# Level-zero handshake and operand-semaphore numbering of the HGRN2 tree recurrence across PE, ACT and DVE

A Trainium2 kernel in raw Bass, reviewed for correctness before it was run.

## The reference

~~~python
import jax, jax.numpy as jnp
from jax import lax
import numpy as np
D_MODEL = 1024
BATCH = 1
SEQ = 256
DEPTH = 2
N_MIXERS = 2
N_ATTN_LAYERS = (DEPTH + 1) // 2
N_HGRN_LAYERS = DEPTH // 2
DILATED_GROUPS = ((128, 1), (512, 4), (2048, 16))
N_GROUPS = len(DILATED_GROUPS)
ATTN_HEADS = 8
ATTN_HEAD_DIM = D_MODEL // ATTN_HEADS
ATTN_WIDTH = ATTN_HEADS * ATTN_HEAD_DIM
NUM_BUCKETS = 32
MAX_DISTANCE = 2048
HGRN_HEADS = 8
HGRN_KDIM = 128
HGRN_VDIM = D_MODEL // HGRN_HEADS
HGRN_FWD = HGRN_HEADS * HGRN_KDIM
HGRN_CHUNK = 64
FFN_HIDDEN = ((8 * D_MODEL // 3 + 255) // 256) * 256
RMS_EPS = 1e-6
kernel_name = "hybrid_dilated_attn_hgrn2_swiglu_adaln"
def rms_norm(x, gain, eps=RMS_EPS):
    xf = x.astype(jnp.float32)
    y = xf * lax.rsqrt(jnp.mean(xf * xf, axis=-1, keepdims=True) + eps)
    return (y * gain.astype(jnp.float32)).astype(x.dtype)
def t5_bucket(dist):
    n = np.asarray(dist, dtype=np.int64)
    max_exact = NUM_BUCKETS // 2
    large = max_exact + (np.log(np.maximum(n, 1) / max_exact)
                         / np.log(MAX_DISTANCE / max_exact)
                         * (NUM_BUCKETS - max_exact)).astype(np.int64)
    large = np.minimum(large, NUM_BUCKETS - 1)
    return np.where(n < max_exact, n, large).astype(np.int32)
def dilated_window_group(q, k, v, bias_j, window, dilation):
    B, S, H, Dh = q.shape
    d = dilation
    blk = window // dilation
    span = d * blk
    s_pad = -(-S // span) * span
    pad = s_pad - S
    if pad:
        padw = ((0, 0), (0, pad), (0, 0), (0, 0))
        q, k, v = jnp.pad(q, padw), jnp.pad(k, padw), jnp.pad(v, padw)
    L = s_pad // d
    nb = L // blk
    def to_sub(t):
        X = t.shape[-1]
        return t.reshape(B, L, d, H, X).transpose(0, 2, 1, 3, 4).reshape(B, d, nb, blk, H, X)
    def from_sub(t):
        X = t.shape[-1]
        return t.reshape(B, d, L, H, X).transpose(0, 2, 1, 3, 4).reshape(B, s_pad, H, X)[:, :S]
    qb, kb, vb = to_sub(q), to_sub(k), to_sub(v)
    def with_prev(t):
        prev = jnp.concatenate([jnp.zeros_like(t[:, :, :1]), t[:, :, :-1]], axis=2)
        return jnp.concatenate([prev, t], axis=3)
    kk, vv = with_prev(kb), with_prev(vb)
    qi = np.arange(blk)[:, None]
    ki = np.arange(2 * blk)[None, :]
    j = blk + qi - ki
    band = (j >= 0) & (j <= blk)
    mask = np.broadcast_to(band, (nb, blk, 2 * blk)).copy()
    mask[0, :, :blk] = False
    mask = jnp.asarray(mask.reshape(1, 1, nb, blk, 1, 2 * blk))
    bias = bias_j[np.clip(j, 0, blk)].transpose(0, 2, 1)
    s = jnp.einsum('brnqhd,brnkhd->brnqhk', qb, kk) * (Dh ** -0.5) + bias
    s = jnp.where(mask, s, -jnp.inf)
    m = jnp.max(s, axis=-1, keepdims=True)
    p = jnp.exp(s - m)
    l = jnp.sum(p, axis=-1, keepdims=True)
    o = jnp.einsum('brnqhk,brnkhd->brnqhd', p, vv) / l
    return from_sub(o), from_sub(m), from_sub(l)
def dilated_attention(h, w_qkv, w_out, q_gain, k_gain, rel_bias):
    B, S, _ = h.shape
    qkv = (h @ w_qkv).astype(jnp.float32).reshape(B, S, N_GROUPS, 3, ATTN_HEADS, ATTN_HEAD_DIM)
    outs, maxes, dens = [], [], []
    for g, (window, dil) in enumerate(DILATED_GROUPS):
        q = rms_norm(qkv[:, :, g, 0], q_gain[g])
        k = rms_norm(qkv[:, :, g, 1], k_gain[g])
        v = qkv[:, :, g, 2]
        steps = window // dil
        bucket = t5_bucket(np.arange(steps + 1) * dil)
        bias_j = rel_bias[bucket, g * ATTN_HEADS:(g + 1) * ATTN_HEADS].astype(jnp.float32)
        o, m, l = dilated_window_group(q, k, v, bias_j, window, dil)
        outs.append(o); maxes.append(m); dens.append(l)
    o = jnp.stack(outs)
    m = jnp.stack(maxes)
    l = jnp.stack(dens)
    wts = l * jnp.exp(m - jnp.max(m, axis=0, keepdims=True))
    out = jnp.sum(wts * o, axis=0) / jnp.sum(wts, axis=0)
    return out.reshape(B, S, ATTN_WIDTH).astype(h.dtype) @ w_out
def hgrn2_mixer(h, w_in, w_out, gnorm_gain, lower_bound):
    B, S, _ = h.shape
    proj = h @ w_in
    q, f, i, g = jnp.split(proj, [HGRN_FWD, 2 * HGRN_FWD, 2 * HGRN_FWD + D_MODEL], axis=-1)
    q = jax.nn.silu(q.astype(jnp.float32))
    lb = lower_bound.astype(jnp.float32)
    fg = lb + (1.0 - lb) * jax.nn.sigmoid(f.astype(jnp.float32))
    logf = jnp.log(fg)
    kin = 1.0 - fg
    nc = S // HGRN_CHUNK
    def chunk(t, dim):
        t = t.reshape(B, S, HGRN_HEADS, dim).transpose(0, 2, 1, 3)
        return jnp.moveaxis(t.reshape(B, HGRN_HEADS, nc, HGRN_CHUNK, dim), 2, 0)
    qc, kc, gc = chunk(q, HGRN_KDIM), chunk(kin, HGRN_KDIM), chunk(logf, HGRN_KDIM)
    vc = chunk(i.astype(jnp.float32), HGRN_VDIM)
    tri = jnp.asarray(np.tril(np.ones((HGRN_CHUNK, HGRN_CHUNK), dtype=bool))[None, None, :, :, None])
    def step(state, xs):
        qq, kq, vq, gq = xs
        G = jnp.cumsum(gq, axis=2)
        diff = G[:, :, :, None, :] - G[:, :, None, :, :]
        decay = jnp.exp(jnp.where(tri, diff, -jnp.inf))
        A = jnp.einsum('bhtk,bhsk,bhtsk->bhts', qq, kq, decay)
        o = jnp.einsum('bhts,bhsv->bhtv', A, vq) + jnp.einsum('bhtk,bhkv->bhtv', qq * jnp.exp(G), state)
        G_last = G[:, :, -1:, :]
        new_state = (jnp.exp(G_last[:, :, 0, :])[..., None] * state
                     + jnp.einsum('bhsk,bhsv->bhkv', kq * jnp.exp(G_last - G), vq))
        return new_state, o
    state0 = jnp.zeros((B, HGRN_HEADS, HGRN_KDIM, HGRN_VDIM), jnp.float32)
    _, o = lax.scan(step, state0, (qc, kc, vc, gc))
    o = jnp.moveaxis(o, 0, 2).reshape(B, HGRN_HEADS, S, HGRN_VDIM).transpose(0, 2, 1, 3)
    o = rms_norm(o, gnorm_gain).reshape(B, S, D_MODEL)
    o = o * jax.nn.silu(g.astype(jnp.float32))
    return o.astype(h.dtype) @ w_out
def swiglu(h, w1, w3, w2):
    return (jax.nn.silu(h @ w1) * (h @ w3)) @ w2
def setup_inputs(seed: int = 0) -> dict:
    key = jax.random.key(seed)
    ks = jax.random.split(key, 20)
    f32 = jnp.float32
    def nrm(k, shape, fan_in, mult=1.0):
        return jax.random.normal(k, shape, f32) * (mult * fan_in ** -0.5)
    def gain(k, shape):
        return 1.0 + 0.05 * jax.random.normal(k, shape, f32)
    return {
        "x": jax.random.normal(ks[0], (BATCH, SEQ, D_MODEL), f32),
        "c": jax.random.normal(ks[1], (BATCH, D_MODEL), f32),
        "rel_bias": 0.5 * jax.random.normal(ks[2], (NUM_BUCKETS, N_GROUPS * ATTN_HEADS), f32),
        "ada_w": nrm(ks[3], (DEPTH, D_MODEL, 6 * D_MODEL), D_MODEL, 0.5),
        "ada_b": 0.02 * jax.random.normal(ks[4], (DEPTH, 6 * D_MODEL), f32),
        "norm_mix": gain(ks[5], (DEPTH, D_MODEL)),
        "norm_ffn": gain(ks[6], (DEPTH, D_MODEL)),
        "attn_w_qkv": nrm(ks[7], (N_ATTN_LAYERS, D_MODEL, N_GROUPS * 3 * ATTN_WIDTH), D_MODEL),
        "attn_w_out": nrm(ks[8], (N_ATTN_LAYERS, ATTN_WIDTH, D_MODEL), ATTN_WIDTH),
        "attn_q_gain": gain(ks[9], (N_ATTN_LAYERS, N_GROUPS, ATTN_HEAD_DIM)),
        "attn_k_gain": gain(ks[10], (N_ATTN_LAYERS, N_GROUPS, ATTN_HEAD_DIM)),
        "hgrn_w_in": nrm(ks[11], (N_HGRN_LAYERS, D_MODEL, 2 * HGRN_FWD + 2 * D_MODEL), D_MODEL),
        "hgrn_w_out": nrm(ks[12], (N_HGRN_LAYERS, D_MODEL, D_MODEL), D_MODEL),
        "hgrn_gnorm": gain(ks[13], (N_HGRN_LAYERS, HGRN_VDIM)),
        "hgrn_lower_bounds": jax.random.normal(ks[14], (DEPTH, HGRN_FWD), f32),
        "ffn_w1": nrm(ks[15], (DEPTH, D_MODEL, FFN_HIDDEN), D_MODEL),
        "ffn_w3": nrm(ks[16], (DEPTH, D_MODEL, FFN_HIDDEN), D_MODEL),
        "ffn_w2": nrm(ks[17], (DEPTH, FFN_HIDDEN, D_MODEL), FFN_HIDDEN),
    }
def reference(x, c, rel_bias, ada_w, ada_b, norm_mix, norm_ffn, attn_w_qkv, attn_w_out,
              attn_q_gain, attn_k_gain, hgrn_w_in, hgrn_w_out, hgrn_gnorm, hgrn_lower_bounds,
              ffn_w1, ffn_w3, ffn_w2):
    p = jax.nn.softmax(hgrn_lower_bounds.astype(jnp.float32), axis=0)
    lbs = jnp.cumsum(p, axis=0) - p[0]
    c_act = jax.nn.silu(c)
    for i in range(DEPTH):
        mod = c_act @ ada_w[i] + ada_b[i]
        sh1, sc1, g1, sh2, sc2, g2 = jnp.split(mod[:, None, :], 6, axis=-1)
        h = rms_norm(x, norm_mix[i]) * (1.0 + sc1) + sh1
        a = i // N_MIXERS
        if i % N_MIXERS == 0:
            y = dilated_attention(h, attn_w_qkv[a], attn_w_out[a], attn_q_gain[a],
                                  attn_k_gain[a], rel_bias)
        else:
            y = hgrn2_mixer(h, hgrn_w_in[a], hgrn_w_out[a], hgrn_gnorm[a], lbs[i])
        x = x + g1 * y
        h = rms_norm(x, norm_ffn[i]) * (1.0 + sc2) + sh2
        x = x + g2 * swiglu(h, ffn_w1[i], ffn_w3[i], ffn_w2[i])
    return x
_drawn_inputs = setup_inputs
def setup_inputs(seed=0):
    import zlib
    import numpy as np
    out = dict(_drawn_inputs(seed))
    spreads = {}
    factors = {'norm_mix': 4.039,
     'attn_q_gain': 8.0,
     'attn_k_gain': 8.0,
     'hgrn_gnorm': 5.375,
     'hgrn_lower_bounds': 3.429,
     'norm_ffn': 3.932}
    for name, (base, spread) in spreads.items():
        noise = np.random.default_rng([zlib.crc32(name.encode()), seed]).standard_normal(out[name].shape)
        drawn = base * np.exp(spread * noise) if base else spread * noise
        out[name] = __import__('jax').numpy.asarray(drawn.astype(out[name].dtype))
    for name, factor in factors.items():
        out[name] = (out[name] * factor).astype(out[name].dtype)
    return out
~~~

## The kernel before

This version read memory that it had not written, or went out of bounds:

~~~text
RuntimeError: Attempt to read data for sbuf tensor small (id: 26) accessed memory that's uninitialized
~~~

Parts that the change does not touch are left out, as marked.

~~~python
from contextlib import ExitStack
import numpy as np
import concourse.bass as bass
from concourse import mybir
ALU = mybir.AluOpType
ACT = mybir.ActivationFunctionType
AX_X = mybir.AxisListType.X
F32 = mybir.dt.float32
F32R = mybir.dt.float32r
I32 = mybir.dt.int32
P = 128
SEQ = 256
D = 1024
KC = D // P
T = SEQ // P
HEADS = 8
GROUPS = ((128, 1), (512, 4), (2048, 16))
NG = len(GROUPS)
BUCKETS = 32
MAX_DISTANCE = 2048
F = ((8 * D // 3 + 255) // 256) * 256
FC = 256
NF = F // FC
EPS = 1e-6
MASKED = -1e30
UNIT = 2048
RAW = 3
SPL = 3
AHEAD = 2
PAIRS = HEADS // 2
QU = 9
ADA_COLS = D
ADA_RING = 2
ADA_BLOCKS = 6 * D // ADA_COLS
LEVELS = 8
M_OUT0 = PAIRS * QU
M_FFN0 = M_OUT0 + 4
M_IN = M_FFN0 + 3 * NF
M_OUT1 = M_IN + 16
M_FFN1 = M_OUT1 + 4
UNITS = M_FFN1 + 3 * NF
# ... lines 42 to 58 left out
def tree_masks():
    s, t = np.meshgrid(np.arange(P), np.arange(P), indexing="ij")
    masks = np.zeros((P, LEVELS, P), np.int32)
    masks[:, 0] = s == t
    for level in range(1, LEVELS):
        h = 1 << (level - 1)
        masks[:, level] = (s // (2 * h) == t // (2 * h)) & (s % (2 * h) < h) & (t % (2 * h) >= h)
    return masks
def hybrid_trunk(nc, a, out):
    TABLE = 2 * P + P - 1
    GH = NG * HEADS
    with ExitStack() as ctx:
        def sb(name, shape, dt=F32):
            return ctx.enter_context(nc.sbuf_tensor(name, shape, dt))
        def sem(name):
            return ctx.enter_context(nc.semaphore(name))
        bank = [ctx.enter_context(nc.psum_tensor(f"bank{i}", [P, 512], F32)) for i in range(8)]
# ... lines 76 to 94 left out
        lbd = sb("lbd", [P, KC])
        small = sb("small", [P, 64])
        eps = sb("eps", [P, 1])
        late_gate = sb("late_gate", [P, D])
# ... lines 99 to 129 left out
        sq = sb("sq", [P, T, 512])
        masks = sb("masks", [P, LEVELS, P], I32)
        def hidT(v, n):
            return v[:, 2 * (n % 2):2 * (n % 2) + 2, :]
        scratch = nc.dram_tensor("bias_rows", (GH, TABLE), F32, kind="Internal").ap()
# ... lines 135 to 137 left out
        names = """x_in rows_in masks_in rel_in tab_out out_done
# ... lines 139 to 147 left out
            yres_t
            r_nat r_tr r_tev r_fg r_k r_ln r_G r_D r_E r_q r_mm r_A r_zero r_o r_oev r_osq r_ored r_oln r_orstd
            r_sg r_on r_otr r_ohi r_olo r_gn""".split()
        s = {n: sem(n) for n in names}
# ... lines 152 to 248 left out
        PURE = PAIRS * QU
# ... lines 250 to 254 left out
        VSTEPS = 45 - M_OUT0
# ... lines 256 to 260 left out
        def _(pe):
# ... lines 262 to 366 left out
                    mm = nc.tensor.matmul(bank[7][:, 0:P], vN[:, pr % 2, kt, c:c + P], probT[:, i * P:(i + 1) * P],
                                          start=i == 0, stop=i == len(todo) - 1)
                mm.then_inc(s["att_pv"], 1)
            def qkv_extra(m):
                pr, j = divmod(m, QU)
                if pr < PAIRS and 3 <= j <= 8:
                    qk_transposes(3 * pr + (j - 3) // 2, (j - 3) % 2)
                if pr >= 1:
                    J = 4 * (pr - 1) + j // 2
                    if j % 2 == 0 and j > 0:
                        att_values(J - 1)
                    if j % 2 == 0 and j < 8:
                        att_scores(J)
                    if j % 2 == 1:
                        att_transposes(J)
            for m in range(PURE):
                qkv_unit(m)
                qkv_extra(m)
                for r in tasks_at(m):
                    reduce_task(r)
            Y = [[bank[0], bank[1]], [bank[2], bank[3]]]
            for v in range(QU):
                if v < 3:
                    if v == 0:
                        pe.wait_ge(s["v_ev"], 2 * PAIRS)
                        pe.wait_ge(s["qk_norm"], 3 * PAIRS)
                    pe.wait_ge(s["ot_ev"], 4 * (v + 1))
                    unit(M_OUT0 + v, oT_hi, oT_lo, 2, 2 * v, 512, Y, v == 0, False)
                qkv_extra(PURE + v)
            pe.wait_ge(s["ot_ev"], 16)
            unit(M_OUT0 + 3, oT_hi, oT_lo, 2, 6, 512, Y, False, True)
            def ffn(f, base):
                q = 2 * f + 1
                pe.wait_ge(s["ada_ev"], 8)
                norm_t(q)
                pe.wait_ge(s["xn_lo"], 4 * (q + 1))
                for r in range(3 * NF):
                    kind, j = ffn_step(r)
                    n = NF * f + j
                    if kind < 2:
                        if kind == 0 and j:
                            pe.wait_ge(s["f_hid"], n)
                        unit(base + r, hT_hi, hT_lo, 4, 4 * kind, 512, [[bank[4]], [bank[5]]], kind == 0, kind == 1)
                    else:
                        pe.wait_ge(s["f_lo"], n + 1)
                        unit(base + r, hidT(oT_hi, n), hidT(oT_lo, n), 2, 0, 512, Y, j == 0, j == NF - 1)
                    jt = 0 if r == 1 else j + 1 if kind == 2 and j < NF - 1 else None
                    if jt is not None:
                        n = NF * f + jt
                        pe.wait_ge(s["f_hid"], n + 1)
                        if n:
                            pe.wait_ge(s["f_lo"], n)
                        for k in range(2):
                            for t in range(T):
                                mm = nc.tensor.transpose(bank[6][:, k * SEQ + t * P:k * SEQ + (t + 1) * P],
                                                         hid[:, t, k * P:(k + 1) * P], ident[:])
                        mm.then_inc(s["f_tr"], 1)
                    if f == 0:
                        for task in tasks_at(M_FFN0 + r):
                            reduce_task(task)
            ffn(0, M_FFN0)
            norm_t(2)
            pe.wait_ge(s["xn_lo"], 12)
            def rec_transposes(c):
                n = {0: 0, 1: 1, 3: 2, 4: 3}[c]
                pe.wait_ge(s["r_nat"], c + 1)
                if n:
                    pe.wait_ge(s["r_tev"], n)
                for h in range(4):
                    for t in range(T):
                        mm = nc.tensor.transpose(bank[6 + h // 2][:, h % 2 * SEQ + t * P:h % 2 * SEQ + (t + 1) * P],
                                                 nat[:, t, h * P:(h + 1) * P], ident[:])
                mm.then_inc(s["r_tr"], 1)
            def rec_level(half, level):
                n = (LEVELS + 1) * half + level
                pe.wait_ge(s["r_q"], n + 1)
                if n:
                    pe.wait_ge(s["r_A"], n)
                if half and level == 0:
                    pe.wait_ge(s["r_oev"], 2)
                if level == 0:
                    q_, k_ = rq, rk
                else:
                    q_ = k_ = rZ[:, level % 2]
                for h in range(4):
                    c = slice(h * P, (h + 1) * P)
                    if level < LEVELS:
                        for t in range(T):
                            tok = slice(h * SEQ + t * P, h * SEQ + (t + 1) * P)
                            mm = nc.tensor.matmul(bank[4 + t][:, c], k_[:, tok], q_[:, tok], start=True, stop=True)
                    else:
                        mm = nc.tensor.matmul(bank[4][:, c], k_[:, h * SEQ:h * SEQ + P],
                                              q_[:, h * SEQ + P:(h + 1) * SEQ], start=True, stop=True)
                mm.then_inc(s["r_mm"], 1)
            def rec_out(half, t):
                pe.wait_ge(s["r_A"], (LEVELS + 1) * (half + 1))
                pe.wait_ge(s["r_nat"], 6 if half else 3)
                for h in range(4):
                    c = slice(h * P, (h + 1) * P)
                    v = slice(half * 512 + h * P, half * 512 + (h + 1) * P)
                    mm = nc.tensor.matmul(bank[4 + t][:, c], Am[:, t, c], rV[:, t, v], start=True, stop=t == 0)
                    if t:
                        mm = nc.tensor.matmul(bank[4 + t][:, c], Am[:, 2, c], rV[:, 0, v], start=False, stop=True)
                mm.then_inc(s["r_o"], 1)
            for c in range(8):
                for j in range(2):
                    if j == 0 and c >= 2:
                        pe.wait_ge(s["r_nat"], c - 1)
                    b = 2 * (c % 2)
                    unit(M_IN + 2 * c + j, hT_hi, hT_lo, 4, 4 * j, 512, [[bank[b]], [bank[b + 1]]], j == 0, j == 1)
                    step = 2 * c + j
                    if step in (2, 4, 8, 10):
                        rec_transposes(step // 2 - 1)
                    for half, level in levels_at(step):
                        rec_level(half, level)
                    if step == 9:
                        for t in range(T):
                            rec_out(0, t)
            for half, level in levels_at(16):
                rec_level(half, level)
            for t in range(T):
                rec_out(1, t)
            for t in range(T):
                pe.wait_ge(s["r_on"], t + 1)
                for g in range(2):
                    n = 2 * t + g
                    if n >= 2:
                        pe.wait_ge(s["r_olo"], n - 1)
                    for h in range(4):
                        mm = nc.tensor.transpose(bank[4 + g][:, h * P:(h + 1) * P],
                                                 rV[:, t, (4 * g + h) * P:(4 * g + h + 1) * P], ident[:])
                    mm.then_inc(s["r_otr"], 1)
            pe.wait_ge(s["r_olo"], 4)
            pe.wait_ge(s["r_nat"], 8)
            for v in range(4):
                unit(M_OUT1 + v, oT_hi, oT_lo, 2, 2 * v, 512, Y, v == 0, v == 3)
            ffn(1, M_FFN1)
        @block.scalar
        def _(act):
            count = {}
            def copy(dst, src):
                return nc.scalar.activation(dst, src, ACT.Copy)
            def round_unit(m):
                if m >= UNITS:
                    return
                act.wait_ge(raw_in[m % RAW], need[m])
                if m >= SPL:
                    act.wait_ge(s["pe_unit"], m - SPL + 1)
                copy(whi[:, m % SPL, :], raw[:, m % RAW, :]).then_inc(s["rounded"], 1)
            def rsqrt(dst, src, ln_sem, out_sem, n, scale):
                nc.scalar.activation(dst, src, ACT.Ln, bias=eps[:, 0:1], scale=scale).then_inc(s[ln_sem], 1)
                act.wait_ge(s[ln_sem], n + 1)
                nc.scalar.activation(dst, dst, ACT.Exp, scale=-0.5).then_inc(s[out_sem], 1)
            def norm_stats(q):
# ... lines 521 to 525 left out
                for t in range(T):
                    if q or t:
                        act.wait_ge(s["xn_ssq"], 2 * q + t)
                    nc.scalar.activation(prob_junk, x[:, t], ACT.Square, accum_out=small[:, t:t + 1]
                                         ).then_inc(s["xn_ssq"], 1)
                act.wait_ge(s["xn_ssq"], 2 * (q + 1))
                rsqrt(small[:, 2:4], small[:, 0:2], "xn_ln", "xn_rstd", q, 1.0 / D)
            def norm_round(q):
                for grp in range(4):
# ... lines 535 to 553 left out
            def qk_rsqrt(n):
                act.wait_ge(s["qk_red"], n + 1)
                if n:
                    act.wait_ge(s["qk_norm"], n)
                rsqrt(small[:, 16:24], small[:, 8:16], "qk_ln", "qk_rstd", n, 1.0 / P)
            def qk_evac(n, which):
                pr, g = divmod(n, 3)
# ... lines 561 to 579 left out
            def att_exp(J):
                w = 768 if J % 2 == 0 else 384
                act.wait_ge(s["att_nm"], J + 1)
                nc.scalar.activation(prob[:, 0:w], prob[:, 0:w], ACT.Exp, bias=small[:, 26:27],
                                     accum_out=small[:, 27:28]).then_inc(s["att_p"], 1)
            def att_evac(J):
                act.wait_ge(s["att_tr"], J + 1)
# ... lines 587 to 598 left out
            def qkv_extra(m):
# ... lines 600 to 609 left out
                if pr >= 1:
                    J = 4 * (pr - 1) + j // 2
# ... lines 612 to 614 left out
                        att_exp(J)
                    if j % 2 == 1:
                        att_evac(J)
            gains = cols[:, GAIN0:GAIN0 + 2 * NG]
            act.wait_ge(s["cols_s"], 2)
            for m in range(PURE):
                round_unit(m + AHEAD)
                qkv_extra(m)
            for v in range(QU):
                if v < 4:
                    round_unit(M_OUT0 + v + AHEAD) if v < 3 else None
                qkv_extra(PURE + v)
            round_unit(M_OUT0 + 3 + AHEAD)
            def ffn(f, base):
                norm_stats(2 * f + 1)
                norm_round(2 * f + 1)
                for r in range(3 * NF):
                    kind, j = ffn_step(r)
                    round_unit(base + r + AHEAD)
                    if kind == 1:
                        n = NF * f + j
                        act.wait_ge(s["pe_unit"], base + r + 1)
                        if n:
                            act.wait_ge(s["f_hid"], n)
                        for t in range(T):
                            i = nc.scalar.activation(sil[:, t], bank[4 + t][:, 0:FC], ACT.Silu)
                        i.then_inc(s["f_sil"], 1)
                    jt = 0 if r == 1 else j + 1 if kind == 2 and j < NF - 1 else None
                    if jt is not None:
                        n = NF * f + jt
                        act.wait_ge(s["f_tr"], n + 1)
                        if n >= 2:
                            act.wait_ge(s["pe_unit"], base_of(n - 2) + 1)
                        copy(hidT(oT_hi, n), bank[6][:].rearrange("p (k t) -> p k t", k=2)).then_inc(s["f_hi"], 1)
            ffn(0, M_FFN0)
            norm_stats(2)
            norm_round(2)
            def rec_exp(half, level):
                n = LEVELS * half + level - 1
                act.wait_ge(s["r_D"], n + 1)
                nc.scalar.activation(rE[:, level % 2], rE[:, level % 2], ACT.Exp).then_inc(s["r_E"], 1)
            def rec_cross(half):
                n = (LEVELS + 1) * half + LEVELS
                act.wait_ge(s["r_mm"], n + 1)
                copy(Am[:, 2], bank[4][:]).then_inc(s["r_A"], 1)
            def rec_out(half):
                act.wait_ge(s["r_o"], 2 * half + 2)
                act.wait_ge(s["r_ored"], 2 * half) if half else None
                for t in range(T):
                    nc.scalar.activation(sq[:, t], bank[4 + t][:], ACT.Square).then_inc(s["r_osq"], 1)
                    copy(rV[:, t, half * 512:(half + 1) * 512], bank[4 + t][:]).then_inc(s["r_oev"], 1)
            for step in range(16):
                c, j = divmod(step, 2)
                round_unit(M_IN + step + AHEAD)
                if j == 1:
                    act.wait_ge(s["pe_unit"], M_IN + step + 1)
                    b = 2 * (c % 2)
                    for t in range(T):
                        src = bank[b + t][:]
                        if c in (2, 5):
                            h = c // 3
                            i = copy(rV[:, t, h * 512:(h + 1) * 512], src)
                        elif c < 6:
                            if c:
                                act.wait_ge(s["r_tr"], {1: 1, 3: 2, 4: 3}[c])
                            i = copy(nat[:, t], src)
                        else:
                            i = nc.scalar.activation(gates[:, t, (c - 6) * 512:(c - 5) * 512], src, ACT.Silu)
                    i.then_inc(s["r_nat"], 1)
                if step == 9:
                    rec_out(0)
                if step in (2, 4, 9, 10):
                    n = {2: 0, 4: 1, 9: 2, 10: 3}[step]
                    act.wait_ge(s["r_tr"], n + 1)
                    if n == 2:
                        act.wait_ge(s["r_q"], LEVELS + 1)
                    if n == 3:
                        act.wait_ge(s["r_mm"], LEVELS + 1)
                    dst = rq if n % 2 == 0 else rk
                    for g in range(2):
                        i = nc.scalar.activation(dst[:, g * 512:(g + 1) * 512], bank[6 + g][:],
                                                 ACT.Silu if n % 2 == 0 else ACT.Sigmoid)
                    i.then_inc(s["r_tev"], 1)
                    if n % 2:
                        act.wait_ge(s["r_fg"], n // 2 + 1)
                        nc.scalar.activation(rG, rE[:, 0], ACT.Ln).then_inc(s["r_ln"], 1)
                for half, level in levels_at(step):
                    if level:
                        rec_exp(half, level)
                    if level == LEVELS:
                        rec_cross(half)
            for half, level in levels_at(16):
                if level:
                    rec_exp(half, level)
                if level == LEVELS:
                    rec_cross(half)
            rec_out(1)
            act.wait_ge(s["r_ored"], 4)
            rsqrt(small[:, 48:64], small[:, 32:48], "r_oln", "r_orstd", 0, 1.0 / P)
            for n in range(4):
                t, g = divmod(n, 2)
                act.wait_ge(s["r_otr"], n + 1)
                act.wait_ge(s["r_gn"], n + 1)
                copy(oT_hi[:, 4 * g:4 * g + 4, t * P:(t + 1) * P], hT4(n)).then_inc(s["r_ohi"], 1)
            for v in range(4):
                round_unit(M_OUT1 + v + AHEAD)
            ffn(1, M_FFN1)
        @block.vector
        def _(dve):
            def fp(v):
                return v.bitcast(F32)
            def split_unit(m):
                if m >= UNITS:
                    return
                dve.wait_ge(s["rounded"], m + 1)
                nc.vector.tensor_tensor(wlo[:, m % SPL, :], raw[:, m % RAW, :], fp(whi[:, m % SPL, :]), ALU.subtract
                                        ).then_inc(s["split"], 1)
            def ada_op(n):
                blk, k = divmod(n, KC)
                dve.wait_ge(ada_in[n % ADA_RING], 16 * (n // ADA_RING + 1))
                if k == 0:
                    dve.wait_ge(s[f"adab_in{blk % 2}"], 16 * (blk // 2 + 1))
                if n:
                    dve.wait_ge(s["ada_used"], n)
                nc.vector.scalar_tensor_tensor(out=acc[:, blk % 2], in0=ada_w[:, n % ADA_RING], scalar=cact[:, k:k + 1],
                                               in1=acc[:, blk % 2], op0=ALU.mult, op1=ALU.add
                                               ).then_inc(s["ada_used"], 1)
            def ada_evac(r, b=7):
                blk, kind, half = TASKS[r]
                layer = blk // ADA_BLOCKS
                dve.wait_ge(s["ada_red"], r + 1)
                src = bank[b][:, 0:KC]
                what = blk % ADA_BLOCKS
                if what in (2, 5):
                    dst = late_gate if (layer, what) == (1, 5) else gate[:, what // 5, :]
                    i = nc.vector.tensor_copy(dst[:, half:half + 512], bank[b][:])
                elif what in (0, 3):
                    i = nc.vector.tensor_copy(mod_b[:, layer, what // 3], src)
                else:
                    i = scale_gain(layer, what // 4, src)
                i.then_inc(s["ada_ev"], 1)
            def scale_gain(layer, sub, src):
                g = cols[:, NORM0 + (2 * sub + layer) * KC:NORM0 + (2 * sub + layer + 1) * KC]
                return nc.vector.scalar_tensor_tensor(out=mod_a[:, layer, sub], in0=src, scalar=1.0, in1=g,
                                                      op0=ALU.add, op1=ALU.mult)
            def norm_scale(q):
                dve.wait_ge(s["xn_rstd"], q + 1)
                for t in range(T):
                    nc.vector.tensor_scalar(xn[:, t], x[:, t], small[:, 2 + t:3 + t], None, ALU.mult
                                            ).then_inc(s["xn_s"], 1)
            def norm_affine(q):
# ... lines 766 to 813 left out
            def qk_reduce(n):
                dve.wait_ge(s["qk_sq"], n + 1)
                if n:
                    dve.wait_ge(s["qk_rstd"], n)
                nc.vector.tensor_reduce(small[:, 8:16], sq[:, :, :].rearrange("p t (h d) -> p (t h) d", d=P), AX_X,
                                        ALU.add).then_inc(s["qk_red"], 1)
            def qk_normalise(n):
# ... lines 821 to 826 left out
                for t in range(T):
                    r = small[:, 16 + 4 * t:20 + 4 * t].rearrange("p (h o) -> p h o", o=1).to_broadcast([P, 4, P])
                    i = nc.vector.tensor_tensor(qkn[:, n % 2, t * 512:(t + 1) * 512].rearrange("p (h d) -> p h d", d=P),
                                                bank[b + t][:].rearrange("p (h d) -> p h d", d=P), r, ALU.mult)
                i.then_inc(s["qk_norm"], 1)
            def att_max(J):
# ... lines 833 to 836 left out
                dve.wait_ge(bias_in[h % 2], 16 * (h // 2 + 1))
                mx = small[:, 24:26]
                if qt:
                    nc.vector.tensor_tensor_reduce(prob[:, 0:512].rearrange("p (g k) -> p g k", g=2),
# ... lines 841 to 845 left out
                    dve.wait_ge(s["att_m"], J + 1)
                    nc.vector.tensor_scalar(small[:, 26:27], mx[:, 0:1], mx[:, 1:2], -1.0, ALU.max, ALU.mult
                                            ).then_inc(s["att_nm"], 1)
                else:
# ... lines 850 to 853 left out
                    dve.wait_ge(s["att_m"], J + 1)
                    nc.vector.tensor_scalar(small[:, 26:27], mx[:, 0:1], -1.0, None, ALU.mult
                                            ).then_inc(s["att_nm"], 1)
            def att_normalise(J):
                w = 768 if J % 2 == 0 else 384
                dve.wait_ge(s["att_p"], J + 1)
                nc.vector.reciprocal(small[:, 28:29], small[:, 27:28]).then_inc(s["att_rs"], 1)
                dve.wait_ge(s["att_rs"], J + 1)
                nc.vector.tensor_scalar(prob[:, 0:w], prob[:, 0:w], small[:, 28:29], None, ALU.mult
                                        ).then_inc(s["att_pn"], 1)
            def att_out(J):
# ... lines 865 to 869 left out
            def qkv_extra(m):
# ... lines 871 to 876 left out
                if pr >= 1:
                    J = 4 * (pr - 1) + j // 2
# ... lines 879 to 895 left out
            split_unit(M_OUT0 + 3 + AHEAD)
            residual(0, M_OUT0 + 3)
            def ffn(f, base):
                q = 2 * f + 1
                norm_scale(q)
                norm_affine(q)
                for r in range(3 * NF):
                    kind, j = ffn_step(r)
                    split_unit(base + r + AHEAD)
                    if kind == 1:
                        n = NF * f + j
                        dve.wait_ge(s["f_sil"], n + 1)
                        if n:
                            dve.wait_ge(s["f_tr"], n)
                        for t in range(T):
                            i = nc.vector.tensor_tensor(hid[:, t], bank[4 + t][:, FC:2 * FC], sil[:, t], ALU.mult)
                        i.then_inc(s["f_hid"], 1)
                    jt = 0 if r == 1 else j + 1 if kind == 2 and j < NF - 1 else None
                    if jt is not None:
                        n = NF * f + jt
                        dve.wait_ge(s["f_hi"], n + 1)
                        nc.vector.tensor_tensor(hidT(oT_lo, n), bank[6][:].rearrange("p (k t) -> p k t", k=2),
                                                fp(hidT(oT_hi, n)), ALU.subtract).then_inc(s["f_lo"], 1)
                    if f == 0:
                        for n in range(3 * r // 2, min(3 * (r + 1) // 2, ADA_BLOCKS * KC)):
                            ada_op(ADA_BLOCKS * KC + n)
                        for task in tasks_at(M_FFN0 + r):
                            ada_evac(task)
                residual(q, base + 3 * NF - 1)
            ffn(0, M_FFN0)
            norm_scale(2)
            norm_affine(2)
            nc.vector.memset(Am, 0.0).then_inc(s["r_zero"], 1)
            dve.wait_ge(s["r_zero"], 1)
            def rec_gates(half):
                dve.wait_ge(s["r_tev"], 2 * half + 2)
                dve.wait_ge(s["lbd_s"], 2)
                for h in range(4):
                    c = 4 * half + h
                    cut = slice(h * SEQ, (h + 1) * SEQ)
                    i = nc.vector.tensor_scalar(rE[:, 0, cut], rk[:, cut], lb[:, 1, c:c + 1], lb[:, 0, c:c + 1],
                                                ALU.mult, ALU.add)
                i.then_inc(s["r_fg"], 1)
                dve.wait_ge(s["r_fg"], half + 1)
                nc.vector.tensor_scalar(rk, rE[:, 0], -1.0, 1.0, ALU.mult, ALU.add).then_inc(s["r_k"], 1)
                dve.wait_ge(s["r_ln"], half + 1)
                for h in range(4):
                    for t in range(T):
                        cut = slice(h * SEQ + t * P, h * SEQ + (t + 1) * P)
                        i = nc.vector.tensor_tensor_scan(rE[:, 1, cut], rG[:, cut], rG[:, cut], 0.0, ALU.add,
                                                         ALU.bypass)
                i.then_inc(s["r_G"], 1)
                dve.wait_ge(s["r_G"], 2 * half + 1)
                nc.vector.tensor_copy(rG, rE[:, 1]).then_inc(s["r_G"], 1)
                dve.wait_ge(s["r_G"], 2 * half + 2)
            def rec_diff(half, level):
                E = rE[:, level % 2]
                if level < LEVELS:
                    h = gh(level)
                    v = lambda y: y.rearrange("p (b two h) -> p b two h", two=2, h=h)
                    G = v(rG)
                    mid = G[:, :, 0, h - 1:h].to_broadcast([P, 1024 // (2 * h), h])
                    nc.vector.tensor_tensor(v(E)[:, :, 0, :], mid, G[:, :, 0, :], ALU.subtract)
                    i = nc.vector.tensor_tensor(v(E)[:, :, 1, :], G[:, :, 1, :], mid, ALU.subtract)
                else:
                    v = lambda y: y.rearrange("p (h t n) -> p h t n", t=2, n=P)
                    G = v(rG)
                    end = G[:, :, 0, P - 1:P].to_broadcast([P, 4, P])
                    nc.vector.tensor_tensor(v(E)[:, :, 0, :], end, G[:, :, 0, :], ALU.subtract)
                    i = nc.vector.tensor_copy(v(E)[:, :, 1, :], G[:, :, 1, :])
                i.then_inc(s["r_D"], 1)
            def rec_scale(half, level):
                n = (LEVELS + 1) * half + level
                if level == 0:
                    dve.wait_ge(s["r_k"], half + 1)
                    nc.vector.tensor_copy(small[:, 30:31], small[:, 30:31]).then_inc(s["r_q"], 1)
                    return
                dve.wait_ge(s["r_E"], LEVELS * half + level)
                if n >= 2:
                    dve.wait_ge(s["r_mm"], n - 1)
                h = gh(level)
                v = lambda y: y.rearrange("p (b two h) -> p b two h", two=2, h=h)
                E = v(rE[:, level % 2])
                Z = v(rZ[:, level % 2])
                nc.vector.tensor_tensor(Z[:, :, 0, :], v(rk)[:, :, 0, :], E[:, :, 0, :], ALU.mult)
                nc.vector.tensor_tensor(Z[:, :, 1, :], v(rq)[:, :, 1, :], E[:, :, 1, :], ALU.mult
                                        ).then_inc(s["r_q"], 1)
            def rec_take(half, level):
                n = (LEVELS + 1) * half + level
                dve.wait_ge(s["r_mm"], n + 1)
                if level == LEVELS:
                    return
                if half and level == 0:
                    dve.wait_ge(s["r_o"], 2)
                for t in range(T):
                    m = masks[:, level, :].rearrange("p (o t) -> p o t", o=1).to_broadcast([P, 4, P])
                    i = nc.vector.copy_predicated(Am[:, t].rearrange("p (h t) -> p h t", h=4), m,
                                                  bank[4 + t][:].rearrange("p (h t) -> p h t", h=4))
                i.then_inc(s["r_A"], 1)
            def rec_norm(half, t):
                n = 2 * half + t
                dve.wait_ge(s["r_osq"], n + 1)
                nc.vector.tensor_reduce(small[:, 32 + 8 * t + 4 * half:36 + 8 * t + 4 * half],
                                        sq[:, t].rearrange("p (h d) -> p h d", d=P), AX_X, ALU.add
                                        ).then_inc(s["r_ored"], 1)
            dve.wait_ge(s["masks_in"], 16)
            for step in range(17):
                if step < 16:
                    split_unit(M_IN + step + AHEAD)
                    if step == 9:
                        for t in range(T):
                            rec_norm(0, t)
                    if step in (4, 10):
                        rec_gates(step // 10)
                        rec_diff(step // 10, 1)
                for half, level in levels_at(step):
                    rec_scale(half, level)
                    if 1 <= level < LEVELS:
                        rec_diff(half, level + 1)
                    rec_take(half, level)
            for t in range(T):
                rec_norm(1, t)
            dve.wait_ge(s["r_orstd"], 1)
            dve.wait_ge(s["r_nat"], 8)
            dve.wait_ge(s["r_oev"], 4)
            for t in range(T):
                v = lambda y: y.rearrange("p (h d) -> p h d", d=P)
                r = small[:, 48 + 8 * t:56 + 8 * t].rearrange("p (h o) -> p h o", o=1).to_broadcast([P, HEADS, P])
                nc.vector.tensor_tensor(v(rV[:, t]), v(rV[:, t]), r, ALU.mult).then_inc(s["r_sg"], 1)
                dve.wait_ge(s["r_sg"], t + 1)
                nc.vector.tensor_tensor(rV[:, t], rV[:, t], gates[:, t], ALU.mult).then_inc(s["r_on"], 1)
            for n in range(4):
                t, g = divmod(n, 2)
                dve.wait_ge(s["r_otr"], n + 1)
                nc.vector.tensor_scalar(hT4(n), bank[4 + g][:].rearrange("p (h t) -> p h t", h=4),
                                        cols[:, GNORM0:GNORM0 + 1], None, ALU.mult).then_inc(s["r_gn"], 1)
                dve.wait_ge(s["r_ohi"], n + 1)
                nc.vector.tensor_tensor(oT_lo[:, 4 * g:4 * g + 4, t * P:(t + 1) * P], hT4(n),
                                        fp(oT_hi[:, 4 * g:4 * g + 4, t * P:(t + 1) * P]), ALU.subtract
                                        ).then_inc(s["r_olo"], 1)
            for v in range(4):
                split_unit(M_OUT1 + v + AHEAD)
            residual(2, M_OUT1 + 3)
            ffn(1, M_FFN1)
ROWS = [("c", 0, 8), ("norm_mix", 8, 16), ("norm_ffn", 24, 16), ("attn_q_gain", 40, 3), ("attn_k_gain", 43, 3),
        ("hgrn_lower_bounds", 46, 16), ("hgrn_gnorm", 62, 1)]
ROW_AP = {"c": "a (k d) -> (a k) d", "norm_mix": "a (k d) -> (a k) d", "norm_ffn": "a (k d) -> (a k) d",
          "attn_q_gain": "a g d -> (a g) d", "attn_k_gain": "a g d -> (a g) d",
          "hgrn_lower_bounds": "a (k d) -> (a k) d", "hgrn_gnorm": "a d -> a d"}
ROW_AP = {k: v for k, v in ROW_AP.items()}
NROWS = 63
NORM0, GAIN0, LB0, GNORM0 = 8, 40, 46, 62
TASKS = [(blk, kind, c0) for blk in range(2 * ADA_BLOCKS)
# ... lines 1049 to 1065 left out
_INS = ["x", "c", "rel_bias", "ada_w", "ada_b", "norm_mix", "norm_ffn", "attn_w_qkv", "attn_w_out", "attn_q_gain",
        "attn_k_gain", "hgrn_w_in", "hgrn_w_out", "hgrn_gnorm", "hgrn_lower_bounds", "ffn_w1", "ffn_w3", "ffn_w2"]
def kernel(**inputs):
# ... lines 1069 to 1076 left out
    for name, v in data.items():
        arrays[f"in_{name}_dram"] = v
        args[name] = nc.dram_tensor(f"in_{name}_dram", v.shape, _mybir.dt.from_np(v.dtype), kind="ExternalInput").ap()
    out = nc.dram_tensor("out_0_dram", (1, SEQ, D), F32, kind="ExternalOutput").ap()
# ... lines 1081 to 1084 left out
~~~

## The change

The recurrence builds its intra-sequence matrix in nine levels per half of the heads. Level zero multiplies `rk` by `rq` directly, while levels one to eight multiply operands that DVE has scaled into `rZ`. The change lets PE start level zero on `r_k`, the signal that `rk` is finished. `r_q` then counts only the eight scaled operands of each half, so the placeholder DVE copy goes away and the waits are renumbered.

~~~diff
--- before.py
+++ after.py
@@ -438,9 +438,12 @@
                                                  nat[:, t, h * P:(h + 1) * P], ident[:])
                 mm.then_inc(s["r_tr"], 1)
             def rec_level(half, level):
                 n = (LEVELS + 1) * half + level
-                pe.wait_ge(s["r_q"], n + 1)
+                if level:
+                    pe.wait_ge(s["r_q"], LEVELS * half + level)
+                else:
+                    pe.wait_ge(s["r_k"], half + 1)
                 if n:
                     pe.wait_ge(s["r_A"], n)
                 if half and level == 0:
                     pe.wait_ge(s["r_oev"], 2)
@@ -686,9 +689,9 @@
                 if step in (2, 4, 9, 10):
                     n = {2: 0, 4: 1, 9: 2, 10: 3}[step]
                     act.wait_ge(s["r_tr"], n + 1)
                     if n == 2:
-                        act.wait_ge(s["r_q"], LEVELS + 1)
+                        act.wait_ge(s["r_q"], LEVELS)
                     if n == 3:
                         act.wait_ge(s["r_mm"], LEVELS + 1)
                     dst = rq if n % 2 == 0 else rk
                     for g in range(2):
@@ -967,9 +970,8 @@
             def rec_scale(half, level):
                 n = (LEVELS + 1) * half + level
                 if level == 0:
                     dve.wait_ge(s["r_k"], half + 1)
-                    nc.vector.tensor_copy(small[:, 30:31], small[:, 30:31]).then_inc(s["r_q"], 1)
                     return
                 dve.wait_ge(s["r_E"], LEVELS * half + level)
                 if n >= 2:
                     dve.wait_ge(s["r_mm"], n - 1)
~~~

## The check

The check is the build for the chip, then a run in the instruction-level simulator with its race detector on. The run must end, and the outputs must be finite and agree with the reference within bounds. The ways it can end:

A. it passes
B. a data race: two accesses to the same memory (SBUF, PSUM or DRAM) that nothing orders, a PSUM bank conflict among them
C. a semaphore race: a wait that different increments can meet, or an increment or clear that is not ordered with a wait and can change what the wait sees
D. deadlock or hang: instructions wait on each other for ever, whether the build finds the cycle, the simulator stops, or the run times out
E. NaN or inf turns up in an output or on the way
F. wrong values: finite, but they differ from the reference by more than the check allows
G. a read of memory that was never written or still holds another tile's data, or an access out of bounds
H. the build refuses the kernel: no space, an operand or instruction that the hardware rules do not allow, or a check of the builder such as low-precision accumulation
I. the chip stops the program with an error

## The review, before the run

**The removed instruction.** `small[:, 30:31]` was copied onto itself. The visible writers of `small` cover columns 0:4, 8:28, 28:29 and 32:64, so nothing shown writes column 30. That matches the reported error, and the read is now gone. The columns 32:48 read by the last `rsqrt` are written by four `rec_norm` slices at 32, 36, 40 and 44. ACT waits for `r_ored` at 4 before reading them.

**Counts on `r_q`.** Its only remaining increment is the second `tensor_tensor` of `rec_scale`, at levels 1 to 8.
- Half 0 gives values 1 to 8 and half 1 gives 9 to 16.
- PE waits for `LEVELS * half + level`, which is 1..8 and 9..16, so each wait matches its own level.
- ACT's wait became `LEVELS` = 8, the increment of half 0 level 8, which is the same instruction as before.
- All increments come from DVE in order.

**Level zero on PE.** It waits for `r_k` at `half + 1`, and `rec_gates` raises `r_k` once per half. `rec_gates` first waits for `r_tev` at `2 * half + 2`, so the ACT write of `rq` is covered as well as the DVE write of `rk`. PE may now overlap the scans and `rec_diff(half, 1)`, but those touch only `rE` and `rG`.

**Reuse of `rq` and `rk`.** ACT overwrites `rq` at step 9.
- The DVE reads are closed by `r_q` >= 8.
- The PE level-zero read is closed because `rec_scale` at level 2 waited for `r_mm` >= 1.
- `rk` is overwritten after `r_mm` >= 9, which is after every half 0 reader.

**Banks 4 and 5.** PE waits for `r_A` >= n before each later level. `r_A` is raised by eight `rec_take` calls and one ACT `rec_cross` per half. The cross needs `r_mm` 9, and PE issues that level only after `r_A` 8, so the two engines' increments stay ordered.
- Half 1 level 0 also waits for `r_oev` >= 2, so the earlier start cannot overwrite what ACT is still squaring or copying.
- The final transposes wait for `r_on`, behind `r_oev` >= 4, and later for `r_olo`.

Four heads share a bank with `start=True`. The Trainium skill's PSUM page says such a start clears written-bits for the bank but leaves data. Each head's pair of matmuls in `rec_out` finishes before the next head starts, so no open sum is lost.

**`rZ`, `rE`, `Am`.**
- `rZ[:, level % 2]` is rewritten after `r_mm` >= n-1, the level two back.
- `rE` is rewritten after `rec_take` of the previous level waited for `r_mm`, which implies that `rec_scale` had finished reading.
- `Am` is zeroed behind `r_zero`. Half 1 waits for `r_o` >= 2 before changing it.

**DVE ordering.** The level-zero `dve.wait_ge(s["r_k"], half + 1)` stays, so the in-engine read of `rk` at level 1 is still fenced. The VectorE page of the Trainium skill says that the DRAIN does not make a same-engine read-after-write safe.

**Numerics.** The exponents are `mid - G` and `G - mid`, both at most zero. The masks for levels 0 to 7 cover each causal 128-block exactly once, and `Am[:, 2]` covers the cross block. Level 8 uses `end - G` on block 0 and `G` on block 1, which agrees with the scan restarting per block. The norm, gate and gain match the reference, though not in order.

**Hang.** ACT step 9 waits in `rec_out(0)` before its own level loop. This works if `levels_at` ends half 0 by step 8 and starts half 1 no earlier than step 10. That table is not shown and does not change. The new waits only drop a dependency.

**Least trust.** Everything behind the first level-zero `rec_take` on DVE may never have run, since the earlier version stopped at the placeholder copy. The unshown `levels_at`, `gh`, `hT4` and any buffer aliasing, together with predicated copies through a broadcast mask, carry the remaining risk of wrong values or a race. The instructions that remain had already passed the build.

A 0.66, B 0.08, C 0.02, D 0.05, E 0.02, F 0.10, G 0.05, H 0.01, I 0.01

Forecast: A

## The result

The version passed the check.

## Why

The earlier run and this one decide the main point. The version before stopped on an uninitialised read of `small`. The only access to `small` that the change touches is the removed line `nc.vector.tensor_copy(small[:, 30:31], small[:, 30:31])`. Apart from that line, the printed code uses columns 0:4, 8:29 and 32:64 of `small`, so column 30 has no printed writer. The copy existed only to raise `r_q` for level zero. The message names no column, but the version without the copy passes.

**The new count.** `r_q` now rises only on the second multiply of `rec_scale`, at levels 1 to 8. That gives 1..8 in half 0 and 9..16 in half 1. PE waits with `pe.wait_ge(s["r_q"], LEVELS * half + level)`, which gives the same numbers.

Keeping the old `n + 1` on PE would have hung (not run). At half 0 level 1 it asks for 2. In code order, DVE's `rec_take(0, 1)` stands before `rec_scale(0, 2)` and waits for `r_mm` at 2. PE raises that only by finishing level 1, and PE would be waiting for the `r_q` increment that `rec_scale(0, 2)` makes.

**Level zero.** PE reads `rq` and `rk` after `pe.wait_ge(s["r_k"], half + 1)`. The increment sits on the DVE instruction that writes the final `rk`. DVE reached it after `dve.wait_ge(s["r_tev"], 2 * half + 2)`, so ACT's writes of both tensors come first. Waiting on `r_tev` alone would have let PE read the raw sigmoid while DVE overwrites it (not run).

The earlier start lets PE run beside the scans and `rec_diff(half, 1)`. These touch `rE` and `rG`, which PE does not read.

**Banks 4 and 5 at half 1 level zero.** PE also waits for `r_A` at 9 and `r_oev` at 2, so the masked takes, the cross copy and ACT's evacuation of half 0 are over. DVE had also passed `rec_norm(0, 1)`, which waits for `r_osq` at 2, before it could raise `r_k` to 2.

**Overwriting `rq` at step 9.** ACT's `act.wait_ge(s["r_q"], LEVELS)` asks for 8, the last scaled operand of half 0. The same step has already run `rec_out(0)`, which waits for `r_o` at 2. That lies behind `r_A` at 9, the level 8 matmul and so `r_q` at 8. The order therefore holds twice.

Leaving `LEVELS + 1` would have hung (not run). The ninth increment belongs to half 1 level 1. DVE reaches it only through `rec_gates(1)`, which waits for `r_tev` at 4. ACT raises `r_tev` to 4 at step 10, after the wait at step 9.

**Reuse of `rZ`.** `dve.wait_ge(s["r_mm"], n - 1)` did not change and still counts nine matmul groups per half. For n = 10 (half 1 level 1) it asks for 9. The last reader of `rZ[:, 1]` was half 0 level 7, which raised `r_mm` to 8. Renumbering this wait to eight per half along with `r_q` would have asked for one too few from half 1 level 3 on. The `rec_take` of the level before, which stands earlier in DVE's order, already waits for more, so that slip alone would not have broken the order.

**What is not settled.** The schedule in `levels_at`, and `gh` and `hT4`, are not printed. The pass shows that they fit together, not with how much slack. No run gives the numeric margin or says whether the earlier start of level zero saves time.

## On a chip

No chip run is shown. The Trainium skill's page on ScalarE activation tables reports shipped table fits with an error bound of 400 ulp for exp, and no run here gives the numeric margin of the many `Exp` factors. The semaphore orders traced above rest on the code.

## The review in hindsight

The forecast was right. Two steps decided it: listing the column ranges written in `small`, which left column 30 without a printed writer, and recounting `r_q` as eight per half against the three printed places that raise it or wait for it.

One argument was longer than needed. For the overwrite of `rq`, the review combined `r_q` >= 8 with the `r_mm` wait of level 2. The `rec_out(0)` call earlier in the same ACT step already implies both. This also shows that too high a number there was the real danger, because it would have hung. The review checked the new value but did not work out what the old one would have done.

Its doubt about code behind the first level-zero take was fair, since the earlier run had stopped at the placeholder copy.

## What to carry to other kernels

An instruction kept only to raise a semaphore still reads its operands, and an in-place copy of a column that nobody writes is an uninitialised read. When such an instruction is removed, list every wait on its semaphore and recount each one over all loop trips, because a wait left at the old number can ask for an increment that lies behind itself. Then check that the signal put in its place covers every operand the consumer reads and that earlier users of what it overwrites are done, and leave alone the semaphores whose own count did not change.
